# A change to a kernel

A Trainium2 kernel in raw Bass. Each change is traced through the code before it is run; then its result is given, and at the end why.

## The inputs

From the reference program:

~~~python
D_MODEL = 1024
BATCH = 1
SEQ = 128
DEPTH = 2
DEC_BATCH = 1
DEC_SEQ = 256
PAST_LEN = 128
GRID_W = 64
N_A_LAYERS = (DEPTH + 1) // 2
N_C_LAYERS = DEPTH // 2
MIX_W = D_MODEL
A_W = MIX_W // 2
HD_A = 64
H_A = A_W // HD_A
W_LORA = 64
A_LORA = 64
G_LORA = 128
A_COLS = 3 * A_W + 2 * W_LORA + 2 * A_LORA + G_LORA
B_W = MIX_W - A_W
H_B = 4
GD_B = B_W // H_B
CHUNK = 128
AB_COLS = A_COLS + 2 * B_W
CONV_W = 31
CONV_HALF = CONV_W // 2
N_KEYS = 128
N_EXPERTS = N_KEYS * N_KEYS
PEER_HEADS = 8
PEER_TOPK = 16
D_QUERY = 256
D_HALF = D_QUERY // 2
PEER_BLOCK = 128
EPS = 1e-6
LN_EPS = 1e-5
GN_EPS = 64e-5
kernel_name = 'hybrid_rwkv7_gmlp_conformer_peer_dit_step'
~~~

The reference program's inputs, by name, type and shape:

~~~text
x_prompt: float32 [1, 128, 1024]
x_sample: float32 [1, 256, 1024]
state_rwkv: float32 [1, 1, 2, 8, 64, 64]
c: float32 [1, 1024]
c_ctx: float32 [1024]
w_mod: float32 [2, 1024, 6144]
b_mod: float32 [2, 6144]
norm1: float32 [2, 1024]
norm2: float32 [2, 1024]
norm_f: float32 [1024]
w_in_ab: float32 [1, 1024, 2944]
mu_a: float32 [1, 1920]
w0: float32 [1, 2, 512]
w2: float32 [1, 2, 64, 512]
a0: float32 [1, 2, 512]
a2: float32 [1, 2, 64, 512]
g2: float32 [1, 128, 512]
k_k: float32 [1, 512]
k_a: float32 [1, 512]
r_k: float32 [1, 512]
lnx_g: float32 [1, 512]
lnx_b: float32 [1, 512]
lnv_g: float32 [1, 512]
lnv_b: float32 [1, 512]
w_s: float32 [1, 4, 128, 128]
b_s: float32 [1, 4, 128]
w_out_ab: float32 [1, 1024, 1024]
w_pw1: float32 [1, 1024, 2048]
b_pw1: float32 [1, 2048]
conv_k: float32 [1, 31, 1024]
conv_b: float32 [1, 1024]
lnc_g: float32 [1, 1024]
lnc_b: float32 [1, 1024]
w_pw2: float32 [1, 1024, 1024]
b_pw2: float32 [1, 1024]
w_query: float32 [2, 1024, 2048]
sub_keys: float32 [2, 2, 128, 128]
expert_u: float32 [2, 16384, 1024]
expert_v: float32 [2, 16384, 1024]
~~~

## The kernel

This version passes the check below. Parts that the changes do not touch are left out, as marked.

~~~python
from contextlib import ExitStack
import numpy as np
import concourse.bass as bass
from concourse import mybir
P = 128
D = 1024
DC = D // P
T_CTX, T_LAT = 128, 256
T = T_CTX + T_LAT
TB = T // P
GROUPS = ((0, T_CTX), (T_CTX, T))
A_W = 512
# ... lines 13 to 15 left out
IN_CH = 23
CHUNK = 64
NCH = T // CHUNK
TS = T + 1
# ... lines 20 to 24 left out
HEADS, TOPK, NK = 8, 16, 128
# ... lines 26 to 30 left out
SEQ_TILES = 16 + NK * 2
# ... lines 32 to 41 left out
SMALL = [
    ("ident", 128), ("mean_d", 128), ("iota", 128), ("zeros", 128), ("b_mod", 96), ("norm1", 16), ("norm2", 16),
# ... lines 44 to 53 left out
def offsets(entries):
    at, out = 0, {}
    for name, n in entries:
        out[name] = (at, n)
        at += n
# ... lines 59 to 71 stand in the diff
    (N_START + JQ, 2, 0, 1),
    (N_START + 3 * JQ, 3, 1, 2),
# ... lines 74 to 78 left out
class Steps:
    def __init__(self, eng, sem):
        self.eng, self.sem, self.n = eng, sem, 0
    def mark(self, ins):
        self.n += 1
        ins.then_inc(self.sem, 1)
    def settle(self):
        self.eng.wait_ge(self.sem, self.n)
    def link(self, ins):
        self.mark(ins)
        self.settle()
def tcol(c):
    return c * CHUNK + (1 if c * CHUNK >= T_CTX else 0)
SEG = ((0, 0, T_CTX), (T_CTX, LAT0, T_LAT))
SCAN = (
# ... lines 94 to 99 stand in the diff
    if d == 0:
        jobs.append(("VTOK", "A"))
# ... lines 102 to 123 left out
def build_trunk(nc, x_t, small_d, mixer_d, w_tiles, e_u, e_v, y_t, s_new, dbg=None):
    ctx = ExitStack()
    with ctx:
        def sb(name, cols, dt=F32):
            return ctx.enter_context(nc.sbuf_tensor(name, [P, cols], dt))
        def sem(name):
            return ctx.enter_context(nc.semaphore(name))
        x_sb = sb("x_sb", DC * T)
        x3 = x_sb[:, :].rearrange("p (c t) -> p c t", t=T)
        ring = sb("ring", RING * D)
        small = sb("small", NSMALL)
        modv = sb("modv", 192)
# ... lines 136 to 142 stand in the diff
            arena = mixers.enter_context(nc.sbuf_tensor("arena", [P, ARENA], F32))
        h3 = h_sb[:, 0:DC * T].rearrange("p (c t) -> p c t", t=T)
        split = sb("split", SPLIT * 2 * D, F32R)
        h_parts = sb("h_parts", 2 * DC * T, F32R)
# ... lines 147 to 156 left out
        bank = [ctx.enter_context(nc.psum_tensor("bank%d" % i, [P, 512], F32)) for i in range(8)]
        def sm(name, a=0, b=None):
            buf, at = (small, SM) if name in SM else (smallm, MX)
            o, n = at[name]
            return buf[:, o + a:o + (n if b is None else b)]
        def ar(o, n):
            assert o + n <= ARENA, (o, n)
            return arena[:, o:o + n]
        mod4 = modv[:, :].rearrange("p (l c g) -> p l c g", l=2, g=2)
# ... lines 166 to 169 left out
        dense_used = sem("dense_tile_used")
# ... lines 171 to 174 left out
        row_ready = sem("mod_rows_evacuated")
        row_mm = sem("mod_rows_transposed")
# ... lines 177 to 182 left out
        pool_init = sem("pool_init")
        a_step = sem("act_step")
        v_step = sem("dve_step")
# ... lines 186 to 192 stand in the diff
        xn_ready = sem("x_normed")
# ... lines 194 to 250 left out
        ZS = o
# ... lines 252 to 289 left out
        zc = ar(0, DC * NROW * ROWP).rearrange("p (c r t) -> p c r t", c=DC, t=ROWP)
        CO = DC * NROW * ROWP
        acc = ar(CO, DC * T).rearrange("p (c t) -> p c t", t=T)
        acq = ar(CO + 3072, DC * T).rearrange("p (c t) -> p c t", t=T)
        accs = ar(CO + 6144, DC * T).rearrange("p (c t) -> p c t", t=T)
# ... lines 295 to 321 left out
        both = take(4096)
# ... lines 323 to 335 left out
        fb = take(T).rearrange("p (b h k) -> p b h k", b=3, k=16)
# ... lines 337 to 343 stand in the diff
        @block.sync
        def _(sp):
            def put(n, src, free, count):
                if free is not None:
                    sp.wait_ge(free, count)
                sl = n % RING
                sp.dma_start(ring[:, sl * D:(sl + 1) * D], src).then_inc(w_land[sl], 16)
            def load(n, src):
                m = n - RING
# ... lines 353 to 363 stand in the diff
                base = POS["peer%d" % l]
                E0 = SEQ_TILES * l
                for k, (kind, j) in enumerate(START):
                    load(base + k, w_tiles[wq + j] if kind == "q" else e_u[l, j])
                for first, uq, vq, _ in PHASES:
                    kinds = [(e_u, uq)] * (uq is not None) + [(e_v, vq)] * (vq is not None)
                    steps = 4 // len(kinds)
                    with sp.Fori(0, JQ // steps) as it:
                        for k in range(4):
                            src, q = kinds[k % len(kinds)]
                            j = val(it, steps, q * JQ + k // len(kinds))
# ... lines 375 to 385 stand in the diff
                sp.dma_start(s_new[d].rearrange("q p i -> p q i"), sm("s0", d * 256, (d + 1) * 256)
                             .rearrange("p (q i) -> p q i", i=HEAD)).then_inc(s_out, 16)
            experts(0, T_Q0)
            for n in range(POS["pw1"], POS["peer1"]):
                load(n, w_tiles[n - POS["pw1"] + T_PW1])
            experts(1, T_Q1)
# ... lines 392 to 394 left out
            if dbg is not None:
                sp.dma_start(dbg, arena[:, :]).then_inc(s_out, 16)
# ... lines 397 to 399 left out
        def _(pool):
            pool.memset(zp[:, :, 0:1], 0.0).then_inc(pool_init, 1)
            pool.memset(zp[:, :, T_CTX + 1:T_CTX + 2], 0.0).then_inc(pool_init, 1)
            pool.memset(zp[:, :, TS + 1:TS + 2], 0.0).then_inc(pool_init, 1)
            pool.memset(epsb[:, 0:1], EPS).then_inc(pool_init, 1)
            pool.memset(epsb[:, 1:2], LN_EPS).then_inc(pool_init, 1)
            pool.memset(epsb[:, 2:3], GN_EPS).then_inc(pool_init, 1)
            def rests(l):
                pool.wait_ge(hi_h, l + 1)
                pool.tensor_tensor(hp4[:, 1], ph, hp4[:, 0].bitcast(F32), ALU.subtract).then_inc(lo_h, 1)
                n0, e0 = POS["peer%d" % l], SEQ_TILES * l
                with pool.Fori(0, SEQ_TILES // 4) as it:
                    for k in range(4):
                        r, p_ = (n0 + k) % RING, (e0 + k) % SPLIT
                        pool.wait_ge(hi_ready, val(it, 4, e0 + k + 1))
                        pool.tensor_tensor(split[:, (2 * p_ + 1) * D:(2 * p_ + 2) * D], ring[:, r * D:(r + 1) * D],
                                           split[:, 2 * p_ * D:(2 * p_ + 1) * D].bitcast(F32), ALU.subtract)\
# ... lines 417 to 419 left out
            pool.memset(zc[:, :, :, :], 0.0).then_inc(pool_init, 1)
            rests(1)
        @block.scalar
# ... lines 423 to 428 stand in the diff
                sq3, h3, root = norm_bufs(which)[:3]
                act.activation(sq3, x3, ACT.Square).then_inc(sq_ready, 1)
                act.wait_ge(ss_ready, u + 1)
# ... lines 432 to 437 stand in the diff
                                                 scale=scale5[:, l, which, c, g:g + 1],
                                                 bias=mod4[:, l, 24 * which + c, g:g + 1])
                        ins.then_inc(h_ready, 1)
# ... lines 441 to 460 stand in the diff
                    act.activation(zp[:, m, 1 + LAT0:1 + TS], ps[:, T_CTX:T], ACT.Copy).then_inc(z_evac, 1)
                else:
                    dst = gu[:, m - 15, :] if m < 19 else gv[:, m - 19, :]
                    act.activation(dst, ps[:, 0:T], ACT.Copy).then_inc(z_evac, 1)
# ... lines 465 to 470 left out
            for g in range(4):
                act.wait_ge(gm_t, g + 1)
                act.activation(gtok[:, g * T:(g + 1) * T], bank[g][:, 0:T], ACT.Copy).then_inc(gm_te, 1)
            act.wait_ge(zs_ready, A_CH)
            act.wait_ge(gm_ev, 4)
            act.activation(th, zs[:, 12, :], ACT.Tanh).then_inc(act_ready, 1)
# ... lines 477 to 482 stand in the diff
            for d in range(2):
# ... lines 484 to 495 left out
                act.activation(rt_, tmp3, ACT.Exp, scale=-DECAY).then_inc(ex_ready, 1)
# ... lines 497 to 502 stand in the diff
                    act.wait_ge(rw_mm, j + 1)
# ... lines 504 to 516 left out
                    if name in ("X", "U"):
                        w = 256 * len(SCAN[d][g])
                        act.activation(dst[:, 0:w], ps[:, 0:w], ACT.Copy).then_inc(rw_evA, 1)
                    else:
                        act.activation(dst, ps[:, :], ACT.Copy).then_inc(rw_evA, 1)
            act.wait_ge(st_in, 5)
            act.activation(gq, gy, ACT.Square).then_inc(act_ready, 1)
            for p in range(4):
                act.wait_ge(st_mm, 12 + p + 1)
# ... lines 526 to 531 stand in the diff
                i = 0 if it is None else it
                act.wait_ge(w_land[r], val(i, 16, 16 * (n // RING + 1)))
                act.wait_ge(tile_used, val(i, 4, SEQ_TILES * l + e + 1))
                act.activation(split[:, 2 * p_ * D:(2 * p_ + 1) * D], ring[:, r * D:(r + 1) * D], ACT.Copy)\
                   .then_inc(hi_ready, 1)
            def peer_act(l):
                E0, U0, V0, M0 = SEQ_TILES * l, NK * l, NK * l, NK * l
# ... lines 539 to 541 left out
                act.activation(hp4[:, 0], ph, ACT.Copy).then_inc(hi_h, 1)
                for e in range(SPLIT):
                    round_tile(l, e)
                for e, (kind, j) in enumerate(START):
                    act.wait_ge(tile_used, E0 + e + 1 + SPLIT)
                    if kind == "q":
                        if j >= 2:
                            act.wait_ge(s_mm, 16 * l + j - 1)
                        act.activation(q_sb[:, j % 2, :], bank[j % 2][:, 0:T], ACT.Copy).then_inc(q_evac, 1)
# ... lines 551 to 558 left out
                for k in range(3):
                    act.wait_ge(route_t, 3 * l + k + 1)
                    act.activation(routeT[:, k, :] if k < 2 else gateT[:, 0, :], bank[2 + k][:, 0:T], ACT.Copy)\
                           .then_inc(route_e, 1)
                last_e = SEQ_TILES
                for first, uq, vq, gq_ in PHASES:
                    w = 2 if uq is not None and vq is not None else 1
                    steps = 4 // w
                    def coef_hi(i, s):
                        v = val(i, steps, V0 + vq * JQ + s)
                        sl = s % 2
                        act.activation(cp4[:, sl, 0, :],
                                       buf4[:, vq % 2, bass.ds(val(i, steps, s), 1), :].rearrange("p o t -> p (o t)"),
                                       ACT.Copy).then_inc(chi, 1)
# ... lines 573 to 600 left out
                for b in range(3):
                    for hf in range(2):
                        act.activation(otok[:, b, hf * 512:(hf + 1) * 512], bank[2 * b + hf][:, :], ACT.Copy)\
                           .then_inc(out_evac, 1)
            def scores(l, j):
# ... lines 606 to 608 left out
                act.activation(sc_sb[:, j % 2, :, :], bank[2 + j % 2][:, 0:T].rearrange("p (b k) -> p b k", k=P),
                               ACT.Copy).then_inc(s_evac, 1)
            peer_act(0)
# ... lines 612 to 618 stand in the diff
                               bias=sm("b_pw1", 8 + m, 9 + m)).then_inc(glu_g, 1)
            act.wait_ge(glu_done, 8)
            act.activation(zc[:, :, 0, HALO + ROW:ROWP], zc[:, :, 1, HALO:2 * HALO], ACT.Copy).then_inc(halo_done, 1)
            act.activation(zc[:, :, 1, 0:HALO], zc[:, :, 0, ROW:HALO + ROW], ACT.Copy).then_inc(halo_done, 1)
# ... lines 623 to 625 left out
            act.activation(lroot, bank[5][:, 0:T], ACT.Sqrt, bias=epsb[:, 1:2]).then_inc(st_rt, 1)
            act.wait_ge(st_in, 7)
# ... lines 628 to 641 stand in the diff
        @block.tensor
        def _(pe):
# ... lines 644 to 646 left out
            def wt(n, c):
                o = (n % RING) * D + c * P
                return ring[:, o:o + P]
            def norm_pe(which=0):
                sq3 = norm_bufs(which)[0]
# ... lines 652 to 654 left out
                for c in range(DC):
                    mm = pe.matmul(bank[0][:, 0:T], sm("mean_d"), sq3[:, c, :], start=(c == 0), stop=(c == DC - 1))
                mm.then_inc(ss_ready, 1)
            def linear(n, out, rhs):
                landed(n)
                for c in range(DC):
                    mm = pe.matmul(out, wt(n, c), rhs[c], start=(c == 0), stop=(c == DC - 1))
                mm.then_inc(dense_used, 1)
            hs = [h3[:, c, :] for c in range(DC)]
# ... lines 664 to 667 left out
            def mod_rows(k):
# ... lines 669 to 675 stand in the diff
                        mm = pe.matmul(bank[2 * (k % 2) + hf][0:2, :], sil[:, c, :], ring[:, o:o + 512],
                                       start=(c == 0), stop=(c == DC - 1))
# ... lines 678 to 693 stand in the diff
                if m >= 4:
                    pe.wait_ge(z_evac, m - 3)
                linear(POS["in"] + m, bank[m % 4][:, 0:T], hs)
            pe.wait_ge(z_evac, IN_CH)
# ... lines 698 to 708 left out
            for g in range(4):
                pe.wait_ge(gm_te, g + 1)
                for b in range(3):
                    out = bank[4 + g][:, b * P:(b + 1) * P]
                    pe.matmul(out, gtok[:, g * T + b * P:g * T + (b + 1) * P], sm("w_sT", g * P, (g + 1) * P),
                              start=True, stop=False)
# ... lines 715 to 724 stand in the diff
                q = slice(d * 64, d * 64 + 64)
# ... lines 726 to 730 left out
                for p in range(4):
                    pe.matmul(bank[p][:, 0:TS], sm("w2", p * P, (p + 1) * P)[q], th[q], start=True, stop=True)\
                      .then_inc(lw_mm, 1)
# ... lines 734 to 740 stand in the diff
                        continue
# ... lines 742 to 750 left out
                    if name in ("X", "U", "S", "Y"):
                        s = g
                        for ci, (chain, c) in enumerate(SCAN[d][s]):
                            which = 0 if chain == "lat" else 1
                            g3, w0 = c // 2, (c % 2) * 4
                            for p in range(4):
# ... lines 757 to 759 left out
                                for hp in range(2):
                                    hh = H(hp)
                                    out = ps[hh, col:col + 64]
                                    so = (which * 2 + s % 2) * 256 + p * 64
# ... lines 764 to 843 left out
            for m in range(8):
# ... lines 845 to 850 stand in the diff
                    o = (2 * ((E0 + e) % SPLIT) + x) * D
                    return split[:, o + a:o + b]
                def product(e, out, chunks):
                    for c in chunks:
                        for x, y in ((0, 0), (0, 1), (1, 0)):
                            mm = pe.matmul(out, part(e, x, c * P, (c + 1) * P), hp4[:, y, c, :],
                                           start=(c == 0 and x == 0 and y == 0), stop=(c == DC - 1 and x == 1))
# ... lines 858 to 868 left out
                for e, (kind, j) in enumerate(START):
                    pe.wait_ge(lo_ready, E0 + e + 1)
                    if kind == "q":
                        if j >= 2:
                            pe.wait_ge(q_evac, 16 * l + j - 1)
                        product(e, bank[j % 2][:, 0:T], range(DC)).then_inc(tile_used, 1)
                    else:
                        pe.wait_ge(gelu_done, U0 + j + 1)
                        product(e, bank[6 + j % 2][:, 0:T], range(DC)).then_inc(tile_used, 1)
# ... lines 878 to 884 left out
                for first, uq, vq, gq_ in PHASES:
# ... lines 886 to 903 left out
                    def values(e, sl, half):
                        outs = [(b, hf) for b in range(3) for hf in range(2)]
                        for b, hf in outs[3 * half:3 * half + 3]:
                            for x, y in ((0, 0), (0, 1), (1, 0)):
                                mm = pe.matmul(bank[2 * b + hf][:, :], cp4[:, sl, x, b * P:(b + 1) * P],
                                               part(e, y, hf * 512, (hf + 1) * 512), start=False, stop=True,
                                               skip_group_check=True)
                        return mm
                    def body(i):
                        for s in range(steps):
# ... lines 914 to 916 left out
                            if uq is not None:
# ... lines 918 to 921 left out
                                product(e, bank[ub][:, 0:T], range(4, DC)).then_inc(tile_used, 1)
# ... lines 923 to 941 left out
                for c in range(DC):
# ... lines 943 to 953 left out
            for m in range(8):
                for w in range(2):
                    if m >= 2:
                        pe.wait_ge(glu_done, m - 1)
                    linear(POS["pw1"] + 2 * m + w, bank[2 * (m % 2) + w][:, 0:T], hs)
            pe.wait_ge(conv_tap, 8 * CONV_W)
            for c in range(DC):
                mm = pe.matmul(bank[4][:, 0:T], sm("mean_d"), acc[:, c, :], start=(c == 0), stop=(c == DC - 1))
            mm.then_inc(st_mm, 1)
            pe.wait_ge(act_ready, 9)
# ... lines 964 to 976 stand in the diff
            norm_pe(2)
        @block.vector
        def _(dve):
# ... lines 980 to 982 left out
            def bc(ap, shape):
                return ap.to_broadcast(shape)
            def norm_dve(which=0):
                sq3, h3, root, rstd = norm_bufs(which)
                final = which == 2
# ... lines 988 to 990 left out
                st.link(dve.reciprocal(rstd, root))
                ins = dve.tensor_tensor(sq3, x3, rstd.unsqueeze(1).to_broadcast([P, DC, T]), ALU.mult)
                if not final:
                    ins.then_inc(xn_ready, 1)
                    return
# ... lines 996 to 1013 stand in the diff
            for m in range(A_CH):
# ... lines 1015 to 1017 left out
                st.link(dve.tensor_tensor(t, zp[:, m, 0:TS], zp[:, m, 2:2 + TS], ALU.add))
                st.link(dve.scalar_tensor_tensor(t, t, 0.5, z, ALU.mult, ALU.subtract))
                dve.scalar_tensor_tensor(zs[:, m, :], t, sm("mu", m, m + 1), z, ALU.mult, ALU.add)\
# ... lines 1021 to 1024 left out
            for g in range(4):
                dve.wait_ge(st_rt, g + 1)
                st.link(dve.reciprocal(gs[:, g, :], gs[:, g, :]))
                st.link(dve.tensor_tensor(gc[:, g, :], gc[:, g, :], gs[:, g, :], ALU.mult))
                dve.tensor_scalar(gc[:, g, :], gc[:, g, :], sm("lnv_g", g, g + 1), sm("lnv_b", g, g + 1),
                                  ALU.mult, ALU.add).then_inc(gm_norm, 1)
            for g in range(4):
                dve.wait_ge(gm_mm, g + 1)
                dve.tensor_tensor(yb[:, g, :], gu[:, g, :], bank[4 + g][:, 0:T], ALU.mult).then_inc(gm_ev, 1)
            dve.wait_ge(zs_ready, A_CH)
# ... lines 1035 to 1040 stand in the diff
            dve.scalar_tensor_tensor(nkk, nkk, -1.0, tmp1, ALU.mult, ALU.mult).then_inc(lw_sum, 1)
            dve.memset(ysum[:, :, T_CTX:LAT0], 0.0)
            for d in range(2):
                dve.wait_ge(lw_ev, 8 * d + 8)
                step = 1 if d == 0 else -1
                for p in range(4):
                    ins = dve.tensor_tensor_scan(tmp3[:, p, ::step], sm("keep", d * TS, (d + 1) * TS)[:, ::step],
                                                 tmp1[:, p, ::step], 0.0, ALU.mult, ALU.add)
                ins.then_inc(lw_sum, 1)
# ... lines 1050 to 1053 left out
                for p in range(4):
                    st.mark(dve.tensor_scalar(tmp2[:, p, :], tmp2[:, p, :], -1.0, sm("k_a", p, p + 1),
                                              ALU.add, ALU.mult))
                st.settle()
                st.link(dve.scalar_tensor_tensor(tmp2, tmp2, 1.0, zs[:, 4:8, :], ALU.add, ALU.mult))
                if d == 0:
                    st.link(dve.tensor_copy(kdsum, tmp2))
                else:
                    st.link(dve.tensor_tensor(kdsum, kdsum, tmp2, ALU.add))
# ... lines 1063 to 1070 left out
                st.mark(dve.tensor_tensor(bt_, bt_, kt_, ALU.mult))
                st.settle()
# ... lines 1073 to 1078 stand in the diff
                def band(lev):
                    o = (d * 6 + lev) * 64
                    return sm("bands", o, o + 64).unsqueeze(1).to_broadcast([P, 8, 64])
                for j, (dd, name, g, e) in enumerate(RW_JOBS):
# ... lines 1083 to 1099 left out
                    elif name == "D0":
                        dve.wait_ge(lt_ready, 18 * d + g + 1)
                        st.mark(dve.tensor_tensor(grp(dm), ps3, eye, ALU.add))
                        dve.tensor_tensor(grp(dT), grp(em), eye, ALU.add).then_inc(rw_evV, 1)
                        dve.wait_ge(rw_evV, RW_EV[j][1])
                        dve.tensor_tensor(grp(em), grp(ltm), band(1), ALU.mult).then_inc(lt_ready, 1)
                    elif name[:2] == "GT":
                        lev = LEVELS.index(int(name[2:]))
                        dve.tensor_tensor(grp(dT), grp(dT), ps3, ALU.add).then_inc(rw_evV, 1)
                        if lev + 1 < len(LEVELS):
                            dve.tensor_tensor(grp(em), grp(ltm), band(lev + 2), ALU.mult).then_inc(lt_ready, 1)
                    elif name[0] == "G":
                        dve.tensor_tensor(grp(dm), grp(dm), ps3, ALU.add).then_inc(rw_evV, 1)
                    elif name == "S":
                        s = g
                        n = len(SCAN[d][s])
                        for ci, (chain, c) in enumerate(SCAN[d][s]):
                            which = 0 if chain == "lat" else 1
                            if chain == "ctx" and s == 1:
                                dst = sm("s0", d * 256, d * 256 + 256)
                            else:
                                dst = st4[:, which, (s + 1) % 2, :]
                            ins = dve.tensor_tensor(
                                dst.rearrange("p (q i) -> p q i", i=HEAD),
                                ps[:, ci * 256:(ci + 1) * 256].rearrange("p (q i) -> p q i", i=HEAD),
                                pC3[:, c, :].unsqueeze(2).to_broadcast([P, 4, HEAD]), ALU.mult)
                            if ci < n - 1:
                                st.mark(ins)
                        ins.then_inc(rw_evV, 1)
                    else:
                        s = g
                        n = len(SCAN[d][s])
                        for ci, (chain, c) in enumerate(SCAN[d][s]):
# ... lines 1133 to 1135 left out
                            if d == 0:
                                ins = dve.tensor_copy(y, yp)
                            else:
                                ins = dve.tensor_tensor(y, y, yp, ALU.add)
                            if ci < n - 1:
                                st.mark(ins)
                        ins.then_inc(rw_evV, 1)
            dve.wait_ge(rw_evV, RW_EV[RW_AT[(1, "Y", 3)]][1])
            st.settle()
            st.link(dve.tensor_tensor(tmp0, kdsum, zs[:, 0:4, :], ALU.mult))
            for p in range(4):
                ins = dve.tensor_scalar(tmp0[:, p, :], tmp0[:, p, :], sm("r_k", p, p + 1), None, ALU.mult)
            ins.then_inc(sc_ready, 1)
            for p in range(4):
                dve.wait_ge(st_mm, 8 + p + 1)
                ins = dve.tensor_tensor(gy[:, p, :], ysum[:, p, :], bank[p][:, 0:TS], ALU.subtract)
            ins.then_inc(st_in, 1)
            dve.wait_ge(st_in, 5)
            dve.wait_ge(st_rt, 8)
            st.link(dve.reciprocal(gmean, gmean))
            st.link(dve.tensor_tensor(gy, gy, gmean, ALU.mult))
            for p in range(4):
                st.mark(dve.tensor_scalar(gy[:, p, :], gy[:, p, :], sm("lnx_g", p, p + 1), sm("lnx_b", p, p + 1),
                                          ALU.mult, ALU.add))
# ... lines 1160 to 1163 left out
            st.link(dve.tensor_tensor(gy, gy, rt_, ALU.add))
            for p in range(4):
                dve.wait_ge(kk_ss, 8 + p + 1)
                for t0, c0, n in SEG:
                    ins = dve.tensor_tensor(ya3[:, p * T + t0:p * T + t0 + n], gy[:, p, c0:c0 + n],
                                            bank[4 + p][:, c0:c0 + n], ALU.mult)
            ins.then_inc(mix_ready, 1)
            def residual(l, gate, c, src, done):
                for g, (a, b) in enumerate(GROUPS):
                    ins = dve.scalar_tensor_tensor(x3[:, c, a:b], src[:, a:b], mod4[:, l, gate + c, g:g + 1],
                                                   x3[:, c, a:b], ALU.mult, ALU.add)
                    if done is not None:
# ... lines 1176 to 1186 stand in the diff
                st.settle()
# ... lines 1188 to 1191 left out
                for n, (v, t) in enumerate(zip(vals, tmps)):
                    ins = dve.max(v[:, 8:16], t)
                    if n == 0 and free is not None:
                        ins.then_inc(free, 1)
                        dve.wait_ge(free, free_n[0])
                    else:
                        st.mark(ins)
# ... lines 1199 to 1202 left out
            def peer_dve(l):
# ... lines 1204 to 1212 left out
                for b in range(3):
                    st.link(dve.tensor_tensor(
                        cand.rearrange("p h (a k) -> p h a k", a=16),
                        sv5[:, b, :, 0, :].unsqueeze(3).to_broadcast([P, 8, 16, 16]),
                        sv5[:, b, :, 1, :].unsqueeze(2).to_broadcast([P, 8, 16, 16]), ALU.add))
# ... lines 1218 to 1220 left out
                dve.tensor_tensor(ge, fv, fv[:, :, :, 0:1].to_broadcast([P, 3, 8, 16]), ALU.subtract)\
# ... lines 1222 to 1229 left out
                pos = sm("iota", 0, 16).unsqueeze(1).unsqueeze(1).to_broadcast(shape)
                for b in range(3):
                    for oh, f, c in ((oh1, fa, 0), (oh2, fb, 1)):
                        st.mark(dve.tensor_tensor(oh, pos, f[:, b].unsqueeze(3).to_broadcast(shape), ALU.is_equal))
                    st.settle()
                    for oh, c in ((oh1, 0), (oh2, 1)):
                        st.mark(dve.tensor_tensor(oh, oh, sif5[:, b, :, c, :].unsqueeze(2).to_broadcast(shape),
                                                  ALU.mult))
                    st.settle()
                    for oh, c in ((oh1, 0), (oh2, 1)):
                        dve.tensor_reduce(routes[:, c, b].rearrange("p (h k) -> p h k", k=16), oh, AX, ALU.add)\
# ... lines 1241 to 1245 left out
                dve.tensor_tensor(routes[:, 2].rearrange("p b (h k) -> p b h k", k=16), ge,
                                  gsum.to_broadcast([P, 3, 8, 16]), ALU.mult).then_inc(route, 1)
# ... lines 1248 to 1253 left out
                for first, uq, vq, gq_ in PHASES:
# ... lines 1255 to 1269 left out
                    def gated_cols(i, s):
                        t = bass.ds(val(i, steps * GRP, s * GRP), GRP)
                        dve.wait_ge(col_ready, val(i, steps, M0 + gq_ * JQ + s + 1))
                        dve.tensor_tensor(oh_g, oh_j.unsqueeze(2).to_broadcast([P, GRP, 3, JQ]),
                                          gateT[:, :, t].rearrange("p y t -> p t y").unsqueeze(3)
                                          .to_broadcast([P, GRP, 3, JQ]), ALU.mult).then_inc(oh_ready, 1)
# ... lines 1276 to 1305 left out
                for c in range(DC):
# ... lines 1307 to 1311 left out
            dve.wait_ge(pool_init, 7)
            for m in range(8):
                dve.wait_ge(glu_g, m + 1)
                dve.scalar_tensor_tensor(
                    zc[:, m, :, HALO:HALO + ROW], bank[2 * (m % 2)][:, 0:T].rearrange("p (r t) -> p r t", t=ROW),
                    sm("b_pw1", m, m + 1), glug[:, m % 2, :].rearrange("p (r t) -> p r t", t=ROW),
                    ALU.add, ALU.mult).then_inc(glu_done, 1)
# ... lines 1319 to 1322 left out
            for m in range(8):
                dve.tensor_scalar(row(acc, m), zc[:, m, :, 0:ROW], sm("conv_k", m, m + 1), sm("conv_b", m, m + 1),
                                  ALU.mult, ALU.add).then_inc(conv_tap, 1)
            with dve.Fori(0, CONV_W - 1) as it:
                for m in range(8):
                    dve.wait_ge(conv_tap, it * 8 + (m + 1))
                    k0 = SM["conv_k"][0]
                    dve.scalar_tensor_tensor(row(acc, m), zc[:, m, :, bass.ds(it + 1, ROW)],
                                             small[:, bass.ds(it * 8 + (k0 + 8 + m), 1)], row(acc, m),
                                             ALU.mult, ALU.add).then_inc(conv_tap, 1)
            dve.wait_ge(st_mm, 17)
            dve.tensor_tensor(accs, acc, bank[4][:, 0:T].unsqueeze(1).to_broadcast([P, DC, T]), ALU.subtract)\
               .then_inc(st_in, 1)
            dve.wait_ge(st_in, 6)
# ... lines 1337 to 1347 stand in the diff
def _constants():
    c = {}
    c["ident"] = np.eye(P)
    c["mean_d"] = np.full((P, P), 1.0 / D)
# ... lines 1352 to 1378 left out
def _tiles(w):
    n = w.shape[1] // P
    return w.reshape(DC, P, n, P).transpose(2, 1, 0, 3).reshape(n, P, D)
def kernel(**inputs):
# ... lines 1383 to 1385 left out
    sm = _constants()
    cc = np.concatenate
    sm["b_mod"] = cc([_cols(a["b_mod"][l]) for l in range(2)], 1)
    sm["norm1"] = cc([_cols(a["norm1"][l]) for l in range(2)], 1)
    sm["norm2"] = cc([_cols(a["norm2"][l]) for l in range(2)], 1)
    sm["norm_f"] = _cols(a["norm_f"])
    sm["mu"] = _cols(a["mu_a"][0])
    sm["w0"] = cc([_cols(a["w0"][0, d]) for d in range(2)], 1)
    sm["a0"] = cc([_cols(a["a0"][0, d]) for d in range(2)], 1)
    for k in ("k_k", "k_a", "r_k", "lnx_g", "lnx_b", "lnv_g", "lnv_b", "b_pw1", "conv_b", "lnc_g", "lnc_b", "b_pw2"):
        sm[k] = _cols(a[k][0])
    sm["conv_k"] = cc([_cols(a["conv_k"][0, w]) for w in range(CONV_W)], 1)
# ... lines 1398 to 1406 left out
    cv = cc([a["c_ctx"].reshape(1, D), a["c"].reshape(1, D)], 0)
    sm["cvec"] = cv.reshape(2, DC, P).transpose(2, 1, 0).reshape(P, 16)
    for k, n in SMALL + MIXER:
        assert sm[k].shape == (P, n), (k, sm[k].shape, n)
    small, mixer = (np.ascontiguousarray(cc([sm[k] for k, _ in part], 1)) for part in (SMALL, MIXER))
# ... lines 1412 to 1419 stand in the diff
              "e_v": a["expert_v"].reshape(2, NK, NK, D)}
    nc = _bacc.Bacc("TRN2", target_bir_lowering=False, num_devices=1)
    ap = {k: nc.dram_tensor("in_" + k, v.shape, F32, kind="ExternalInput").ap() for k, v in arrays.items()}
    y_t = nc.dram_tensor("y_t", (D, T), F32, kind="ExternalOutput").ap()
# ... lines 1424 to 1430 left out
~~~

## The check

Each version is built for the chip and then run in the instruction-level simulator with its race detector on. The run must end, and the outputs must be finite and agree with the reference within bounds. A version can fail by a data race, a semaphore race, a deadlock, NaN or inf, wrong values, a read of memory that it has not written, or a refusal by the build. The simulator fills memory that was never written with NaN and refuses most reads of bytes that still belong to an earlier tile. The race detector takes semaphore waits and drains, with what follows from them, as order. Queue order serves between TensorE's matmuls and transposes, except in the row-tile case below; on another engine it does not order a compute instruction's write after an earlier compute instruction's read, whatever the distance. It also counts as data races, when nothing orders them, two engines on one PSUM bank and 32-partition quadrant, reads included; two matmuls from different row tiles of one tiling mode into one bank and quadrant; and two Pool instructions in which different Q7 cores both read or both write the same 16 partitions, the cores being counted from each operand's start partition. A wait on an engine's compute instruction covers its earlier compute instructions. Most reads of SBUF or PSUM bytes last written under another tensor's name are refused, padding included.

## Change 1, to the kernel above

~~~diff
--- before.py
+++ after.py
@@ -59,13 +59,19 @@
     return out, at
 SM, NSMALL = offsets(SMALL)
 MX, NMIXER = offsets(MIXER)
-POS = {"mod": 0, "in": 96, "out": 119, "peer0": 127}
-POS["pw1"] = POS["peer0"] + SEQ_TILES
-POS["pw2"] = POS["pw1"] + 16
-POS["peer1"] = POS["pw2"] + 8
+STREAM = [("mod%d" % _k, DC) for _k in range(6)] + [("in", IN_CH), ("mod6", DC), ("mod7", DC), ("mod8", DC), ("out", 8),
+                                                ("mod9", DC), ("peer0", SEQ_TILES), ("pw1", 16), ("mod10", DC),
+                                                ("pw2", 8), ("mod11", DC), ("peer1", SEQ_TILES)]
+POS, _at = {}, 0
+for _part, _n in STREAM:
+    POS[_part] = _at
+    _at += _n
 N_DENSE0 = POS["peer0"]
+N_DENSE = POS["peer1"] - SEQ_TILES
+T_Q0, T_PW1, T_Q1 = N_DENSE0, N_DENSE0 + 16, N_DENSE + 16
+def dense(n):
+    return n + 1 - (SEQ_TILES if n >= POS["pw1"] else 0)
 START = [("q", j) for j in range(16)] + [("u", j) for j in range(JQ)]
-T_MOD, T_IN, T_OUT, T_Q0, T_PW1, T_PW2, T_Q1 = 0, 96, 119, 127, 143, 159, 167
 N_START = len(START)
 PHASES = (
     (N_START, 1, None, 0),
@@ -94,6 +100,7 @@
     ((("lat", 2), ("ctx", 0)), (("lat", 3), ("ctx", 1)), (("lat", 4),), (("lat", 5),)),
     ((("lat", 5), ("ctx", 1)), (("lat", 4), ("ctx", 0)), (("lat", 3),), (("lat", 2),)),
 )
+MOD_COL = 448
 LEVELS = (2, 4, 8, 16, 32)
 def pair_jobs(d):
     jobs = [("LT", "V"), ("LAK", "V"), ("MRB", "V"), ("MRK", "V")]
@@ -136,7 +143,8 @@
         scale = sb("scale", 2 * 2 * 16)
         silc = sb("silc", 16)
         epsb = sb("epsb", 4)
-        ARENA = 31500
+        MROW = 2 * D
+        ARENA = 44096 - NMIXER - DC * T - 4
         with ExitStack() as mixers:
             h_sb = mixers.enter_context(nc.sbuf_tensor("h_sb", [P, DC * T + 4], F32))
             smallm = mixers.enter_context(nc.sbuf_tensor("smallm", [P, NMIXER], F32))
@@ -186,7 +194,8 @@
         g_step = sem("pool_step")
         silc_ready = sem("silc_ready")
         mod_evac = sem("mod_evacuated")
-        mod_ready = sem("mod_ready")
+        mod_ready = sem("mod_scale_ready")
+        mod_added = sem("mod_bias_added")
         sq_ready = sem("squares_ready")
         ss_ready = sem("mean_square_ready")
         rt_ready = sem("root_ready")
@@ -337,7 +346,7 @@
         ge = take(T).rearrange("p (b h k) -> p b h k", b=3, k=16)
         gsum = take(24).rearrange("p (b h k) -> p b h k", b=3, k=1)
         routes = take(3 * T).rearrange("p (k b x) -> p k b x", k=3, b=3)
-        mrow = arena[0:2, ZS:ZS + 2 * D]
+        mrow = arena[0:2, ARENA - MROW:ARENA]
         def norm_bufs(which):
             return (sq3, h3, root, rstd) if which == 0 else (psq, ph, proot, prstd)
         block = ctx.enter_context(nc.Block())
@@ -353,11 +362,11 @@
                 if m < 0:
                     put(n, src, None, 0)
                 elif m < N_DENSE0:
-                    put(n, src, dense_used, m + 1)
+                    put(n, src, dense_used, dense(m))
                 elif m < POS["pw1"]:
                     put(n, src, lo_ready, m - N_DENSE0 + 1)
                 elif m < POS["peer1"]:
-                    put(n, src, dense_used, N_DENSE0 + m - POS["pw1"] + 1)
+                    put(n, src, dense_used, dense(m))
                 else:
                     put(n, src, lo_ready, SEQ_TILES + m - POS["peer1"] + 1)
             def experts(l, wq):
@@ -375,11 +384,11 @@
                             put(base + first + k, src[l, bass.ds(j, 1), :, :].rearrange("o i d -> (o i) d"),
                                 lo_ready, val(it, 4, E0 + first + k - RING + 1))
             sp.dma_start(small[:, :], small_d).then_inc(s_small, 16)
-            for n in range(4):
+            for n in range(24):
                 load(n, w_tiles[n])
             sp.dma_start(x3, x_t.rearrange("(c p) t -> p c t", p=P)).then_inc(s_x, 16)
             sp.dma_start(smallm[:, :], mixer_d).then_inc(s_mixer, 16)
-            for n in range(4, N_DENSE0):
+            for n in range(24, N_DENSE0):
                 load(n, w_tiles[n])
             sp.wait_ge(rw_evV, RW_EV[RW_AT[(1, "S", 1)]][1])
             for d in range(2):
@@ -423,6 +432,14 @@
         def _(act):
             st = Steps(act, a_step)
             norm_n = [0]
+            def mod_evac(k):
+                act.wait_ge(dense_used, dense(POS["mod%d" % k] + 7))
+                if k >= 2:
+                    act.wait_ge(row_mm, k - 1)
+                for hf in range(2):
+                    ins = act.activation(mrow[:, (k % 2) * D + hf * 512:(k % 2) * D + (hf + 1) * 512],
+                                         bank[2 * (k % 2) + hf][0:2, :], ACT.Copy)
+                ins.then_inc(row_ready, 1)
             def norm_act(l, which):
                 u = norm_n[0]
                 norm_n[0] += 1
@@ -432,6 +449,7 @@
                 act.activation(root, bank[0][:, 0:T], ACT.Sqrt, bias=epsb[:, 0:1]).then_inc(rt_ready, 1)
                 if which < 2:
                     act.wait_ge(xn_ready, u + 1)
+                    act.wait_ge(mod_ready, 2 * l + which + 1)
                     for c in range(DC):
                         for g, (a, b) in enumerate(GROUPS):
                             ins = act.activation(h3[:, c, a:b], sq3[:, c, a:b], ACT.Identity,
@@ -441,20 +459,13 @@
             act.sem_inc(gelu_done, 2)
             act.wait_ge(s_small, 16)
             act.activation(silc[:, :], sm("cvec"), ACT.Silu).then_inc(silc_ready, 1)
+            act.wait_ge(pool_init, 6)
+            for k in range(6):
+                mod_evac(k)
             act.wait_ge(s_x, 16)
-            act.wait_ge(pool_init, 6)
-            for k in range(12):
-                act.wait_ge(dense_used, 8 * k + 8)
-                if k >= 2:
-                    act.wait_ge(row_mm, k - 1)
-                for hf in range(2):
-                    ins = act.activation(mrow[:, (k % 2) * D + hf * 512:(k % 2) * D + (hf + 1) * 512],
-                                         bank[2 * (k % 2) + hf][0:2, :], ACT.Copy)
-                ins.then_inc(row_ready, 1)
-            act.wait_ge(mod_ready, 3)
             norm_act(0, 0)
             for m in range(IN_CH):
-                act.wait_ge(dense_used, POS["in"] + m + 1)
+                act.wait_ge(dense_used, dense(POS["in"] + m))
                 ps = bank[m % 4]
                 if m < A_CH:
                     st.mark(act.activation(zp[:, m, 1:1 + T_CTX], ps[:, 0:T_CTX], ACT.Copy))
@@ -477,6 +488,7 @@
             act.activation(sg, zs[:, 14, :], ACT.Sigmoid).then_inc(act_ready, 1)
             act.wait_ge(kk_sq, 1)
             act.activation(tmp2, nkk, ACT.Square).then_inc(act_ready, 1)
+            mod_evac(6)
             for p in range(4):
                 act.wait_ge(kk_ss, p + 1)
                 act.activation(tmp1[:, p, :], bank[p][:, 0:TS], ACT.Sqrt).then_inc(kk_rt, 1)
@@ -497,6 +509,7 @@
                 act.activation(kt_, tmp3, ACT.Exp, scale=DECAY).then_inc(ex_ready, 1)
                 act.wait_ge(lw_sum, 2 * d + 3)
                 act.activation(at_, tmp1, ACT.Exp, scale=-DECAY).then_inc(ex_ready, 1)
+                mod_evac(7 + d)
                 for j, (dd, name, g, e) in enumerate(RW_JOBS):
                     if dd != d or e != "A":
                         continue
@@ -526,6 +539,7 @@
                 act.activation(gmean[:, p, :], bank[4 + p][:, 0:TS], ACT.Sqrt, bias=epsb[:, 2:3]).then_inc(st_rt, 1)
             act.wait_ge(res_done, 1)
             norm_act(0, 1)
+            mod_evac(9)
             def round_tile(l, e, sem_count=None, it=None):
                 n = POS["peer%d" % l] + e
                 r, p_ = n % RING, (SEQ_TILES * l + e) % SPLIT
@@ -612,7 +626,7 @@
             act.wait_ge(out_used, 16)
             norm_act(1, 0)
             for m in range(8):
-                act.wait_ge(dense_used, N_DENSE0 + 2 * m + 2)
+                act.wait_ge(dense_used, dense(POS["pw1"] + 2 * m + 1))
                 if m >= 2:
                     act.wait_ge(glu_done, m - 1)
                 act.activation(glug[:, m % 2, :], bank[2 * (m % 2) + 1][:, 0:T], ACT.Sigmoid,
@@ -628,14 +642,16 @@
             for c in range(DC):
                 act.activation(h3[:, c, :], accs[:, c, :], ACT.Silu, scale=sm("lnc_g", c, c + 1),
                                bias=sm("lnc_b", c, c + 1)).then_inc(conv_act, 1)
+            mod_evac(10)
             for m in range(8):
-                act.wait_ge(dense_used, N_DENSE0 + 16 + m + 1)
+                act.wait_ge(dense_used, dense(POS["pw2"] + m))
                 if m >= 2:
                     act.wait_ge(res_done, m)
                 act.activation(pw2t[:, m % 2, :], bank[m % 4][:, 0:T], ACT.Identity,
                                bias=sm("b_pw2", m, m + 1)).then_inc(pw2_ev, 1)
             act.wait_ge(res_done, 9)
             norm_act(1, 1)
+            mod_evac(11)
             peer_act(1)
             act.wait_ge(out_used, 32)
             norm_act(0, 2)
@@ -669,7 +685,7 @@
                 if k >= 2:
                     pe.wait_ge(row_ready, k - 1)
                 for c in range(DC):
-                    n = 8 * k + c
+                    n = POS["mod%d" % k] + c
                     landed(n)
                     for hf in range(2):
                         o = (n % RING) * D + hf * 512
@@ -678,16 +694,18 @@
                     mm.then_inc(dense_used, 1)
             def mod_turn(k):
                 pe.wait_ge(row_ready, k + 1)
+                if k >= 2:
+                    pe.wait_ge(mod_added, k - 1)
                 for c in range(8):
-                    o = 2 * (8 * k + c)
+                    o = MOD_COL + 16 * (k % 2) + 2 * c
                     mm = pe.matmul(bank[7][:, o:o + 2], mrow[:, (k % 2) * D + c * P:(k % 2) * D + (c + 1) * P],
                                    sm("ident", 0, 2)[0:2], start=True, stop=True)
                 mm.then_inc(row_mm, 1)
-            for k in range(12):
+            for k in range(6):
                 mod_rows(k)
                 if k >= 1:
                     mod_turn(k - 1)
-            mod_turn(11)
+            mod_turn(5)
             norm_pe()
             pe.wait_ge(h_ready, 8)
             for m in range(IN_CH):
@@ -715,10 +733,14 @@
                     mm = pe.matmul(out, sm("ones")[0:1], sm("b_s", g * P, (g + 1) * P)[0:1], start=False,
                                    stop=True)
                 mm.then_inc(gm_mm, 1)
+            mod_rows(6)
             pe.wait_ge(act_ready, 7)
             pe.wait_ge(gm_ev, 4)
+            pe.wait_ge(row_ready, 7)
             for p in range(4):
                 pe.matmul(bank[p][:, 0:TS], sm("head_sum"), tmp2[:, p, :], start=True, stop=True).then_inc(kk_ss, 1)
+            mod_turn(6)
+            pe.wait_ge(mod_added, 7)
             def H(hp):
                 return slice(hp * 64, hp * 64 + 64)
             for d in range(2):
@@ -734,7 +756,10 @@
                     pe.matmul(bank[4 + p][:, 0:TS], sm("a2", p * P, (p + 1) * P)[q], zs[q, 13, :], start=True,
                               stop=True).then_inc(lw_mm, 1)
                 pe.wait_ge(lw_ev, 8 * d + 8)
+                mod_rows(7 + d)
+                mod_turn(7 + d)
                 pe.wait_ge(sc_ready, d + 1)
+                pe.wait_ge(mod_added, 8 + d)
                 eye = sm("eye64")
                 for j, (dd, name, g, e) in enumerate(RW_JOBS):
                     if dd != d:
@@ -845,6 +870,9 @@
                 linear(POS["out"] + m, bank[m][:, 0:T], ys)
             pe.wait_ge(res_done, 1)
             norm_pe(1)
+            mod_rows(9)
+            mod_turn(9)
+            pe.wait_ge(mod_added, 10)
             def peer_pe(l):
                 E0, U0, V0, M0 = SEQ_TILES * l, NK * l, NK * l, NK * l
                 def part(e, x, a, b):
@@ -964,13 +992,18 @@
             for c in range(DC):
                 mm = pe.matmul(bank[5][:, 0:T], sm("mean_d"), acq[:, c, :], start=(c == 0), stop=(c == DC - 1))
             mm.then_inc(st_mm, 1)
+            mod_rows(10)
             pe.wait_ge(conv_act, 8)
+            mod_turn(10)
             for m in range(8):
                 if m >= 4:
                     pe.wait_ge(pw2_ev, m - 3)
                 linear(POS["pw2"] + m, bank[m % 4][:, 0:T], hs)
             pe.wait_ge(res_done, 9)
             norm_pe(1)
+            mod_rows(11)
+            mod_turn(11)
+            pe.wait_ge(mod_added, 12)
             pe.wait_ge(h_ready, 32)
             peer_pe(1)
             pe.wait_ge(out_used, 32)
@@ -996,18 +1029,22 @@
                 st.link(ins)
                 dve.tensor_tensor(h3, sq3, sm("norm_f").unsqueeze(2).to_broadcast([P, DC, T]), ALU.mult)\
                    .then_inc(y_ready, 1)
-            dve.wait_ge(row_mm, 12)
-            st.link(dve.tensor_tensor(modv[:, :].rearrange("p (c g) -> p c g", g=2),
-                                      bank[7][:, 0:192].rearrange("p (c g) -> p c g", g=2),
-                                      sm("b_mod").unsqueeze(2).to_broadcast([P, 96, 2]), ALU.add))
-            for l in range(2):
-                for n in range(2):
-                    ins = dve.scalar_tensor_tensor(
+            def mod_add(k):
+                dve.wait_ge(row_mm, k + 1)
+                o = MOD_COL + 16 * (k % 2)
+                dve.tensor_tensor(modv[:, 16 * k:16 * k + 16].rearrange("p (c g) -> p c g", g=2),
+                                  bank[7][:, o:o + 16].rearrange("p (c g) -> p c g", g=2),
+                                  sm("b_mod", 8 * k, 8 * k + 8).unsqueeze(2).to_broadcast([P, 8, 2]), ALU.add)\
+                   .then_inc(mod_added, 1)
+                dve.wait_ge(mod_added, k + 1)
+                l, n = k // 6, k % 6 // 3
+                if k % 3 == 1:
+                    dve.scalar_tensor_tensor(
                         scale5[:, l, n], mod4[:, l, 24 * n + 8:24 * n + 16], 1.0,
                         sm("norm%d" % (n + 1), 8 * l, 8 * l + 8).unsqueeze(2).to_broadcast([P, 8, 2]),
-                        ALU.add, ALU.mult)
-                    if (l, n) != (0, 0):
-                        ins.then_inc(mod_ready, 1)
+                        ALU.add, ALU.mult).then_inc(mod_ready, 1)
+            for k in range(6):
+                mod_add(k)
             norm_dve()
             dve.wait_ge(pool_init, 3)
             dve.wait_ge(s_mixer, 16)
@@ -1035,6 +1072,7 @@
             for p in range(4):
                 ins = dve.tensor_scalar(nkk[:, p, :], zs[:, 4 + p, :], sm("k_k", p, p + 1), None, ALU.mult)
             ins.then_inc(kk_sq, 1)
+            mod_add(6)
             dve.wait_ge(kk_rt, 4)
             st.link(dve.tensor_scalar(tmp1, tmp1, 1e-12, None, ALU.max))
             st.link(dve.reciprocal(tmp1, tmp1))
@@ -1073,6 +1111,7 @@
                 dve.tensor_tensor(rt_, rt_, zs[:, 0:4, :], ALU.mult)
                 dve.tensor_tensor(kt_, kt_, tmp2, ALU.mult)
                 dve.tensor_tensor(at_, at_, nkk, ALU.mult).then_inc(sc_ready, 1)
+                mod_add(7 + d)
                 strict = sm("strict", 64 * d, 64 * d + 64).unsqueeze(1).to_broadcast([P, 8, 64])
                 incl = sm("incl", 64 * d, 64 * d + 64).unsqueeze(1).to_broadcast([P, 8, 64])
                 eye = sm("eye64").unsqueeze(1).to_broadcast([P, 8, 64])
@@ -1176,11 +1215,12 @@
                         ins.then_inc(done, 1)
                 return ins
             for m in range(8):
-                dve.wait_ge(dense_used, POS["out"] + m + 1)
+                dve.wait_ge(dense_used, dense(POS["out"] + m))
                 ins = residual(0, 16, m, bank[m], None)
             ins.then_inc(res_done, 1)
             dve.wait_ge(res_done, 1)
             norm_dve(1)
+            mod_add(9)
             def top16(rows, vals, idxs, tmps, free=None):
                 for r, v in zip(rows, vals):
                     st.mark(dve.max(v[:, 0:8], r))
@@ -1337,11 +1377,13 @@
             dve.wait_ge(st_rt, 9)
             st.link(dve.reciprocal(lrstd, lroot))
             dve.tensor_tensor(accs, accs, lrstd.unsqueeze(1).to_broadcast([P, DC, T]), ALU.mult).then_inc(st_in, 1)
+            mod_add(10)
             for m in range(8):
                 dve.wait_ge(pw2_ev, m + 1)
                 residual(1, 16, m, pw2t[:, m % 2, :], None).then_inc(res_done, 1)
             dve.wait_ge(res_done, 9)
             norm_dve(1)
+            mod_add(11)
             peer_dve(1)
             dve.wait_ge(out_used, 32)
             norm_dve(2)
@@ -1412,8 +1454,9 @@
     pw1 = _tiles(a["w_pw1"][0])
     pw1 = pw1.reshape(2, 8, P, D).transpose(1, 0, 2, 3).reshape(16, P, D)
     mod = [a["w_mod"][l].reshape(DC, P, 6, D).transpose(2, 0, 1, 3).reshape(48, P, D) for l in range(2)]
-    w = cc(mod + [_tiles(a["w_in_ab"][0]), _tiles(a["w_out_ab"][0]),
-            _tiles(a["w_query"][0]), pw1, _tiles(a["w_pw2"][0]), _tiles(a["w_query"][1])], 0)
+    w = cc([mod[0], _tiles(a["w_in_ab"][0]), mod[1][0:24], _tiles(a["w_out_ab"][0]), mod[1][24:32],
+            _tiles(a["w_query"][0]), pw1, mod[1][32:40], _tiles(a["w_pw2"][0]), mod[1][40:48],
+            _tiles(a["w_query"][1])], 0)
     e_u = np.ascontiguousarray(a["expert_u"].reshape(2, NK, NK, DC, P).transpose(0, 2, 4, 3, 1)).reshape(2, NK, P, D)
     x_t = np.ascontiguousarray(cc([a["x_prompt"][0], a["x_sample"][0]], 0).T)
     arrays = {"x_t": x_t, "small": small, "mixer": mixer, "w_tiles": w, "e_u": e_u,
~~~

### Trace

1. The diff in order.
 - Tables: `STREAM`/`POS` rebuilt, `dense(n)`, `T_*` recomputed, `MOD_COL = 448`.
 - SBUF: `ARENA` resized; `mrow` moved to the arena tail, partitions 0:2.
 - Semaphores: `mod_ready` renamed, `mod_added` new.
 - SP: ring waits use `dense(m)`; 24 tiles are loaded before `x3`.
 - ACT: `mod_evac(k)` copies banks 2*(k%2)+hf to `mrow`, called for 0..5, then 6, 7, 8, 9, 10, 11; `norm_act` waits `mod_ready`.
 - PE: `mod_rows(k)` writes the same banks; `mod_turn(k)` writes bank 7, columns 448+16*(k%2) on; both spread over the program, with `mod_added` waits.
 - DVE: `mod_add(k)` reads those 16 columns of bank 7 into `modv`, then the scales for k%3 == 1.
 - Host: `w` reordered.

2. Stream against weights. 6*8 = 48, in 23 -> 71, mod6..8 24 -> 95, out 8 -> 103, mod9 8 -> 111 = `N_DENSE0`. `w` has 48, 23, 24, 8, 8, so queries start at tile 111, as `T_Q0` says. pw1 starts at 127 = `T_PW1`. SEQ_TILES is 16+256 = 272, so `N_DENSE` = 111+16+8+8+8 = 151 and `T_Q1` = 167; in `w`, 127+16+8+8+8 = 167. The load between pw1 and peer1 covers 40 tiles, matching pw1, mod10, pw2, mod11.

3. Dense counts. `dense(0)` is 1 and `dense(110)` is 111. `POS["pw1"]` is 111+272 = 383, and `dense(383)` = 112, the next increment. PE consumes mod0..5, in, mod6, mod7, mod8, out, mod9, then pw1, mod10, pw2, mod11: the stream order, with one `dense_used` per tile. Values agree.

4. Could the early loads hang? SP puts 24 tiles before `x3`. PE needs `silc_ready` (from `small`) and ACT needs `pool_init` 6; neither needs `x3`. For k = 2, PE waits `row_ready` 1, which ACT gives after `dense_used` 8. No cycle here, whatever RING is (its line is left out).

5. Row banks 0..3 at start. `mod_rows(2)` rewrites banks 0,1 after `pe.wait_ge(row_ready, k - 1)` = 1, which covers the evacuation of k = 0. `mod_evac(2)` rewrites `mrow` half 0 after `row_mm` 1, so turn 0 has read it. Both rotations are closed.

6. Bank 7 at start. PE order is rows 0, rows 1, turn 0, rows 2, turn 1, rows 3, turn 2, ..., rows 5, turn 4, turn 5. DVE runs `mod_add(0)`..`mod_add(5)` alongside. Turn 0 writes columns 448..463 of bank 7 on 128 partitions (stationary `mrow` is 2 x 128) and raises `row_mm` to 1. `mod_add(0)` passes `dve.wait_ge(row_mm, 1)` and reads bank 7 columns 448..463 on all 128 partitions.

7. What holds turn 1 behind that read? It runs `pe.wait_ge(row_ready, 2)`; the `mod_added` wait stands under `if k >= 2`, so turn 1 has none. `row_ready` 2 comes from ACT `mod_evac(1)`, which waits `dense_used` 16 and nothing from DVE. In between PE does `mod_rows(2)`, whose waits are `row_ready` 1 and landed tiles; the visible part of the ring path waits `dense_used`, again PE's own count. So turn 1's writes to columns 464..479 are unordered against the DVE read of 448..463.

8. Do disjoint columns save it? Both are in bank 7 and all four quadrants, with different engines. The Trainium skill's PSUM page states that a TensorE write and a VectorE read on the same bank and quadrant collide even at disjoint columns, and that guarding is by bank and quadrant, not by address. The check counts that as a data race.

9. Middle and last trips. Turn 3 waits `row_ready` 4 and `mod_added` 2, so `mod_add(0)` and `mod_add(1)` are finished while `mod_add(2)` may be reading bank 7. Turn 5 waits `mod_added` 4, leaving `mod_add(4)` open; moreover turn 5 directly follows turn 4 on PE, with only `row_ready` 6 between. The wait `k - 1` protects the two 16-column halves; it needs one count more to protect the bank. ACT's `row_mm` k-1 wait is on PE, so it brings no DVE order either.

10. Later turns. Turn 6 waits `mod_added` 5. `mod_add(5)` precedes DVE's first norm, and PE reaches turn 6 after `gm_ev` 4, which DVE issues later with waits on its own chain; covered. `pe.wait_ge(mod_added, 7)`, then 8 + d, 10 and 12 close turns 6 to 9 and 11 before other work; after turn 10, pw2 uses banks 0..3 only, and turn 11 follows `res_done` 9, which is after `mod_add(10)`.

11. Late row banks. Rows 6 use banks 0,1 after all four `gm_te`. The `kk_ss` matmuls reuse them after `row_ready` 7. Rows 7 and 8 follow `lw_ev` 8d+8. Rows 9 use 2,3 after `res_done` 1; rows 10 use 0,1 after the `conv_tap` wait that follows every GLU product. None opens a conflict.

12. Late deadlock? For k = 10, ACT evacuates after its `conv_act` increments, PE turns after `conv_act` 8, and DVE adds before its residuals; pw2 follows turn 10. `mod_ready` comes from k = 1, 4, 7, 10, and `norm_act` asks 1, 2, 3, 4: each add precedes the norm that needs it.

13. Space and aliasing. `RING`, part of `SMALL` and most arena offsets are left out, so neither the total nor the tail's neighbours can be formed. `mrow` is written by ACT under the name `arena` before PE reads it.

14. Weighing. The arithmetic and the handshakes close; the bank 7 rotation does not. Turn 1 against `mod_add(0)`, repeated through turn 5, is unordered on every run because no wait links them, and it comes at the start of the program, ahead of any output. The forecast is a data race as a PSUM bank conflict between PE and DVE on bank 7.

Verdict before the run: it fails with a data race (chance of passing: 5 in 100).

### Result

The version failed with a data race.

~~~text
PsumBankConflict: PSUM bank conflict (core 0): PE WRITE(bank7) and the earlier DVE READ(bank7) both use PSUM bank 7, partitions 0-31, and nothing orders them: the earlier instruction is DVE instruction #1 and engine PE is only synchronized with DVE instructions through #0.
Prior Instruction I-12540 : DVE TensorTensor wait:S[mod_rows_transposed]>=1 out=[dt.float32@modv_set:[[192, 128], [1, 16]]] in=[dt.float32@bank7_set+448:[[512, 128], [1, 16]], dt.float32@small_set+512:[[1472, 128], [1, 8], [0, 2]]] op=AluOpType.add  update:S[mod_bias_added]++1
Current Instruction I-3345 :  PE Matmult wait:S[mod_rows_evacuated]>=2 out=[dt.float32@bank7_set+464:[[512, 128], [1, 2]]] in=[dt.float32@small_set:[[1472, 2], [1, 2]], dt.float32@arena_set+34495:[[35519, 2], [1, 128]]] start_tensor_calc=True stop_tensor_calc=True tile_size=(32, 128) tile_position=(0, 0) 
~~~

## Trying a fix

Steps 6 to 9 found this fault: the write of bank 7 at +464, waiting `mod_rows_evacuated` 2, is turn 1, and DVE instruction #1, the read at +448, is `mod_add(0)`. The repair must make turn k wait `mod_added` k, from turn 1 on; `mod_turn` covers every turn at once.

~~~diff
--- before.py
+++ after.py
@@ -695,6 +695,6 @@
             def mod_turn(k):
                 pe.wait_ge(row_ready, k + 1)
-                if k >= 2:
-                    pe.wait_ge(mod_added, k - 1)
+                if k >= 1:
+                    pe.wait_ge(mod_added, k)
                 for c in range(8):
                     o = MOD_COL + 16 * (k % 2) + 2 * c
~~~

Turn k now follows `mod_add(k - 1)`, so no earlier DVE read of bank 7 from this rotation stays open. No cycle arises: `mod_add(k - 1)` needs `row_mm` k, which turn k - 1 has already raised. Turns 6 to 11 ask only for adds that DVE reaches without them. The remaining risk is a second fault that the first hid, above all a tenant of the arena tail under `mrow`, whose offsets are left out. Chance of passing: 84 in 100.

The patched version passed the check.

The run confirms the patch: the reported pair is gone, and no second fault showed in the arena tail or elsewhere; the patched version was not run on a chip. It cures the fault by finishing each add before the next turn, giving up the overlap of `mod_turn(k)` with `mod_add(k - 1)`. From turn 6 on the raised count only repeats order that other waits already give. No other place needs mending.

## Why change 1 failed

The deciding rule is in the check: two engines on one PSUM bank and quadrant need order, reads included, and two column halves are still one bank. The Trainium skill's PSUM page agrees.

In the first kernel DVE read these results from bank 7 in one instruction, after `dve.wait_ge(row_mm, 12)`, so every turn was finished.

A chip would be harmed wherever the two overlap: the skill page reports `PSUM_COLLISION` and wrong data for colliding reads.

The trace in hindsight. The trace's forecast was right, and steps 6 to 8 decided it. Step 9's recount also holds: turns 3 and 5 wait `mod_added` 2 and 4, leaving `mod_add(2)` and `mod_add(4)` open; those later pairs are likely, since the message names only the first. Step 4 left RING unknown and step 13 left the space sum open; the build ran, and the message prints an arena of 35519 columns. The failing run did not reach the later turns of steps 10 to 12, but the patched version keeps those places and passed.

To carry over. When one bulk PSUM read is split into many that alternate with matmul writes, count the consumer's semaphore per bank and quadrant: two column halves of one bank are not a double buffer, so each write needs the previous read finished.
